# A change to a kernel

A Trainium2 kernel in raw Bass. Each change is traced through the code before it is run; then its result is given, and at the end why.

## The inputs

From the reference program:

~~~python
D_MODEL = 1024
BATCH = 1
SEQ = 512
DEPTH = 2
DEC_BATCH = 1
DEC_SEQ = 32
PAST_LEN = 256
CHUNK = 64
Q_BLOCK = 128
HEAD_DIM = 64
N_DIFF_HEADS = D_MODEL // 256
N_SB_HEADS = D_MODEL // 128
N_FOX_HEADS = D_MODEL // HEAD_DIM
DIFF_W = N_DIFF_HEADS * 2 * HEAD_DIM
SB_W = N_SB_HEADS * HEAD_DIM
FOX_W = N_FOX_HEADS * HEAD_DIM
ROPE_DIM = HEAD_DIM // 4
ROPE_THETA = 500000.0
N_EXPERTS = 16
N_GROUPS = 4
EXPERTS_PER_GROUP = N_EXPERTS // N_GROUPS
TOP_K = 2
D_EXPERT = D_MODEL // 2
N_EVEN = (DEPTH + 1) // 2
N_ODD = DEPTH // 2
FORGET_BIAS_INIT = 3.0
EPS = 1e-6
kernel_name = 'hybrid_stream_diff_sb_fox_moe_step'
_drawn_inputs = setup_inputs
def setup_inputs(seed: int = 0) -> dict:
    key = jax.random.key(seed)
    ks = iter(jax.random.split(key, 40))
    def nrm(shape, scale=1.0):
        return jax.random.normal(next(ks), shape, jnp.float32) * scale
    D = D_MODEL
    return {
        'x_prompt': nrm((BATCH, SEQ, D)),
        'x_sample': nrm((DEC_BATCH, DEC_SEQ, D)),
        'c_prompt': nrm((BATCH, D)),
        'c_sample': nrm((DEC_BATCH, D)),
        'cache_diff_k': nrm((N_EVEN, DEC_BATCH, PAST_LEN, N_DIFF_HEADS, 2 * HEAD_DIM)),
        'cache_diff_v': nrm((N_EVEN, DEC_BATCH, PAST_LEN, N_DIFF_HEADS, 2 * HEAD_DIM)),
        'cache_sb_k': nrm((N_EVEN, DEC_BATCH, PAST_LEN, N_SB_HEADS, HEAD_DIM)),
        'cache_sb_v': nrm((N_EVEN, DEC_BATCH, PAST_LEN, N_SB_HEADS, HEAD_DIM)),
        'cache_fox_k': nrm((N_ODD, DEC_BATCH, PAST_LEN, N_FOX_HEADS, HEAD_DIM)),
        'cache_fox_v': nrm((N_ODD, DEC_BATCH, PAST_LEN, N_FOX_HEADS, HEAD_DIM)),
        'cache_fox_logf': jax.nn.log_sigmoid(FORGET_BIAS_INIT + nrm((N_ODD, DEC_BATCH, PAST_LEN, N_FOX_HEADS))),
        'w_ada': nrm((DEPTH, D, 6 * D), 0.5 * D ** -0.5),
        'b_ada': nrm((DEPTH, 6 * D), 0.02),
        'norm_mix': 1.0 + nrm((DEPTH, D), 0.02),
        'norm_ffn': 1.0 + nrm((DEPTH, D), 0.02),
        'w_in_even': nrm((N_EVEN, D, 3 * DIFF_W + 3 * SB_W), D ** -0.5),
        'w_out_even': nrm((N_EVEN, DIFF_W + SB_W, D), (DIFF_W + SB_W) ** -0.5),
        'diff_lq1': nrm((N_EVEN, HEAD_DIM), 0.1),
        'diff_lk1': nrm((N_EVEN, HEAD_DIM), 0.1),
        'diff_lq2': nrm((N_EVEN, HEAD_DIM), 0.1),
        'diff_lk2': nrm((N_EVEN, HEAD_DIM), 0.1),
        'diff_subln': 1.0 + nrm((N_EVEN, 2 * HEAD_DIM), 0.02),
        'w_in_odd': nrm((N_ODD, D, 3 * FOX_W + N_FOX_HEADS), D ** -0.5),
        'b_forget': FORGET_BIAS_INIT + nrm((N_ODD, N_FOX_HEADS), 0.1),
        'w_out_odd': nrm((N_ODD, FOX_W, D), FOX_W ** -0.5),
        'w_router': nrm((D, N_EXPERTS), D ** -0.5),
        'b_router': nrm((N_EXPERTS,), 0.01),
        'w_gate': nrm((DEPTH, N_EXPERTS, D, D_EXPERT), D ** -0.5),
        'w_up': nrm((DEPTH, N_EXPERTS, D, D_EXPERT), D ** -0.5),
        'w_down': nrm((DEPTH, N_EXPERTS, D_EXPERT, D), D_EXPERT ** -0.5),
        'norm_final': 1.0 + nrm((D,), 0.02),
    }
def setup_inputs(seed=0):
    import zlib
    import numpy as np
    out = dict(_drawn_inputs(seed))
    spreads = {}
    factors = {}
    for name, (base, spread) in spreads.items():
        noise = np.random.default_rng([zlib.crc32(name.encode()), seed]).standard_normal(out[name].shape)
        drawn = base * np.exp(spread * noise) if base else spread * noise
        out[name] = __import__('jax').numpy.asarray(drawn.astype(out[name].dtype))
    for name, factor in factors.items():
        out[name] = (out[name] * factor).astype(out[name].dtype)
    return out
~~~

## The kernel

This version passes the check below. Parts that the changes do not touch are left out, as marked.

~~~python
from contextlib import ExitStack
import numpy as np
import concourse.bass as bass
from concourse import mybir
F32 = mybir.dt.float32
F32R = mybir.dt.float32r
BF16 = mybir.dt.bfloat16
I32 = mybir.dt.int32
ALU = mybir.AluOpType
ACT = mybir.ActivationFunctionType
X = mybir.AxisListType.X
P = 128
D = 1024
KD = D // P
# ... lines 15 to 19 left out
N_DIFF, N_SB, N_FOX = D // 256, D // 128, D // HD
QKV = 3 * D
CB = 512
NE, NG, EPG = 16, 4, 4
DE = D // 2
KE = DE // P
EPS = 1e-6
NEG = -1e30
LAM_INIT = 0.8 - 0.6
# ... lines 29 to 38 left out
    def __init__(self, eng, sem, base=0):
        self.eng, self.sem, self.base, self.n = eng, sem, base, 0
# ... lines 41 to 48 left out
def encoder_step(nc, a, out, rope_dram):
    ctx = ExitStack()
    with ctx:
        def sb(name, shape, dt=F32):
            return ctx.enter_context(nc.sbuf_tensor(name, shape, dt))
        def sems(prefix, *names):
            return {n: ctx.enter_context(nc.semaphore(f"{prefix}_{n}")) for n in names}
# ... lines 56 to 61 left out
        def r32(ap):
            return bass.AP(tensor=rounded[ap.tensor.name], offset=ap.offset, ap=ap.ap)
# ... lines 64 to 70 left out
        arena = sb_both("arena", [P, TILES * QKV])
        ring = sb_both("ring", [P, 3, KD * CB])
# ... lines 73 to 99 left out
        lam = sb("lam", [P, 8])
# ... lines 101 to 103 left out
        wf = sb_both("wf", [P, 2, 256])
# ... lines 105 to 116 left out
        gates = sb("gates", [P, 2, TILES])
        bank = [ctx.enter_context(nc.psum_tensor(f"bank{i}", [P, 512], F32)) for i in range(8)]
# ... lines 119 to 125 stand in the diff
            phase_no[name] += 1
            eng.drain()
            eng.sem_inc(g["phase"], 1)
            eng.wait_ge(g["phase"], 4 * phase_no[name])
        def settle(eng):
            eng.sem_inc(g["settled"], 1)
        block = ctx.enter_context(nc.Block())
# ... lines 133 to 139 stand in the diff
            PH[n] = 4 * (i + 1)
        def setup_pool(pool):
# ... lines 142 to 154 left out
            pool.memset(silu_c[:, :, :], 0.0).then_inc(g["const"], 1)
            pool.wait_ge(g["const"], 1)
# ... lines 157 to 200 left out
        def rest_sync(sp):
            rest = [
                (wr[:, :, :], a["w_router"].rearrange("(k p) e -> p k e", p=P)),
                (br[:, :], a["b_router"].partition_broadcast(P)),
                (wf[:, 1, 0:P].rearrange("p (k e) -> p k e", e=N_FOX), a["w_in_odd"][0, :, QKV:QKV + N_FOX].rearrange("(k p) e -> p k e", p=P)),
                (bf_t[:, :], a["b_forget"].rearrange("a h -> h a")),
            ]
            for dst, src in rest:
                sp.dma_start(dst, src).then_inc(g["load_rest"], 16)
            sp.dma_start(rope[:, 0:NT, :, :].rearrange("p t a b -> p t (a b)"),
                         rope_dram[0:SEQ, :].rearrange("(t p) c -> p t c", p=P)).then_inc(g["load_rope"], 16)
            sp.dma_start(rope[0:DEC, NT, :, :].rearrange("p a b -> p (a b)"),
                         rope_dram[SEQ:TOK, :]).then_inc(g["load_rope"], 16)
            sp.dma_start(logf[:, 4:6, :], a["cache_fox_logf"][0, 0].rearrange("(t p) h -> p t h", p=P)).then_inc(g["load_rope"], 16)
        AD = sems("ada", "w0", "w1", "bias", "mv", "row", "spread", "shift", "stored", "mix", "ffn", "out")
# ... lines 216 to 227 left out
        def ada_store_before(sp, l, c, b):
            sp.wait_ge(AD["row"], c)
            sp.dma_start(mod_rows[l, :, bass.ds((b - 1) * CB, CB)], ada_row[:, :]).then_inc(AD["stored"], 16)
# ... lines 231 to 234 left out
        def ada_matvec(pe, c, acc):
            for h in range(2):
# ... lines 237 to 239 left out
                last.then_inc(AD["mv"], 1)
# ... lines 241 to 245 left out
        def ada_add(dve, c, acc):
            dve.wait_ge(AD["mv"], 2 * c + 2)
            dve.wait_ge(AD["bias"], 16 * c + 16)
            ada_rows(dve, ada_row, acc).then_inc(AD["row"], 1)
        def mod_load(sp, l, v, dst, sem):
# ... lines 251 to 274 stand in the diff
            norm_load(sp, l)
        def norm_load(sp, l):
            sp.dma_start(normg, a["norm_mix"][l, :].partition_broadcast(P)).then_inc(AD["mix"], 16)
        def out_load(sp, l):
# ... lines 279 to 281 left out
            sp.dma_start(normg, a["norm_ffn"][l, :].partition_broadcast(P)).then_inc(AD["ffn"], 16)
            mod_load(sp, l, 5, bc[:, G2], "ffn")
        def ada_pe(pe):
            pe.sem_inc(AD["w0"], 48)
            pe.sem_inc(AD["w1"], 48)
            for c in range(4):
# ... lines 288 to 301 stand in the diff
            pe.wait_ge(AD["row"], c + 1)
            if c >= 2:
                pe.wait_ge(AD["shift"], 2 * c - 2)
            for grp in range(2):
# ... lines 306 to 308 left out
                nc.tensor.matmul(spread_bank(c, grp)[0:n, :], ident[0:2, grp:grp + 1].to_broadcast([2, n]), pre_row[:, CB * c:CB * c + CB],
                                 start=True, stop=True).then_inc(AD["spread"], 1)
        def ada_act(act):
            act.preload_act_table_set("natural_log_exp_and_others")
            act.wait_ge(g["load_x"], 32)
            for j in range(TILES):
                row_rstd(act, 0, j)
            for c in range(2):
                for grp in range(2):
# ... lines 318 to 326 stand in the diff
                    n = (P, DEC)[grp]
                    dve.wait_ge(AD["spread"], 2 * c + grp + 1)
                    cc = slice(CB * (c - 2), CB * (c - 1))
                    ins = dve.scalar_tensor_tensor(out=mod1[0:n, 1, grp, cc], in0=spread_bank(c, grp)[0:n, :], scalar=1.0,
# ... lines 331 to 346 stand in the diff
        NORM_NO = {"norm_mix0": 0, "norm_ffn0": 1, "norm_mix1": 2, "norm_ffn1": 3}
# ... lines 348 to 354 left out
        def row_rstd(act, o, j, summed=None):
            s, t = NORM, TILE_ORDER[j]
# ... lines 357 to 364 left out
            act.activation(z, ss[0:r, t:t + 1], ACT.Ln, scale=1.0 / D, bias=eps[0:r, :]).then_inc(s["self"], 1)
# ... lines 366 to 406 left out
                dve.tensor_copy(sample_T[:, 4 * half:4 * half + 4, :], row_turned(0, half)).then_inc(s["smp"], 1)
        def row_pool(pool, l):
            s, o = NORM, 2 * l
            for flat in (hT_flat, hT2_flat):
                pool.tensor_copy(r32(flat[:, KD * TOK:HT_LEN]), ones[:, 0:P - DEC])
            for j in (0, 2, 4):
                t = TILE_ORDER[j]
                r = rows(t)
                pool.wait_ge(s["scaled"], TILES * o + j + 1)
                pool.tensor_tensor(h_rows[0:r, t, :], h_rows[0:r, t, :], scale_shift(f"norm_mix{l}", t)[1],
                                   ALU.add).then_inc(s["shifted"], 1)
# ... lines 418 to 465 left out
        NB, BW = 8, 3 * P
        UNITS = NB * TILES
        DIFF_UNITS = N_DIFF * TILES
        SAMPLE = SEQ
        FU = sems("fu", "raw0", "raw1", "hi", "lo", "mm", "smp", "ev_a", "ev_v", "ev_s")
# ... lines 471 to 479 left out
        def fuse_load(sp, l, b):
            g_b = NB * l + b
            if b >= 1:
                sp.wait_ge(FU["lo"], 4 * g_b)
                sp.wait_ge(FU["smp"], g_b)
            if l == 1:
                w = a["w_in_odd"][0][:, 0:QKV].rearrange("(k p) (s c) -> p k s c", p=P, s=3)
                c0 = P * b
            else:
                w = a["w_in_even"][0][:, 3 * CB * (b // N_DIFF):3 * CB * (b // N_DIFF + 1)].rearrange("(k p) (s c) -> p k s c", p=P, s=3)
                c0 = P * (b % N_DIFF)
            for h in range(2):
                dst = fu_raw[:, 4 * BW * h:4 * BW * (h + 1)].rearrange("p (k s c) -> p k s c", k=4, s=3)
                for k in range(4):
                    sp.dma_start(dst[:, k, :, :], w[:, 4 * h + k, :, c0:c0 + P]).then_inc(FU[f"raw{h}"], 16)
# ... lines 495 to 501 left out
        def fuse_low(dve, l, b, q):
            dve.wait_ge(FU["hi"], 4 * (NB * l + b) + q + 1)
            c = slice(2 * BW * q, 2 * BW * (q + 1))
            dve.tensor_tensor(r32(fu_lo[b % 2][:, c]), fu_raw[:, c], f32(fu_hi[b % 2][:, c]), ALU.subtract).then_inc(FU["lo"], 1)
        def fuse_product(pe, l, n, k0, k1):
# ... lines 507 to 514 left out
            hi, lo = r32(by_row(fu_hi[b % 2])), r32(by_row(fu_lo[b % 2]))
# ... lines 516 to 588 left out
        F0 = sems("f0", "past0", "past1", "lam", "rope_self", "roped", "tr", "tr_ev", "o_ev")
        DF = sems("df", "s", "m", "e", "self_v", "w", "pt", "pt_ev", "pv", "sq", "ss", "self_a", "rs", "normed")
        SB = sems("sb", "z", "self_a", "e", "sp", "r", "tri", "w", "pv")
# ... lines 592 to 636 left out
        def even_pool(pool):
            heads = lambda n: a["cache_" + n][0, 0].rearrange("(t p) h d -> p t (h d)", p=P)
            def past(i):
# ... lines 640 to 646 left out
                pool.dma_start(f0_pk[i % 2], heads(n + "_k")[:, :, c0:c0 + P]).then_inc(F0[f"past{i % 2}"], 16)
                pool.dma_start(f0_pv[i % 2], heads(n + "_v")[:, :, c0:c0 + P]).then_inc(F0[f"past{i % 2}"], 16)
            def store(b):
                prompt_rows_out(pool, b)
                sample_rows_out(pool, b)
                if b < N_DIFF:
                    pool.wait_ge(F0["roped"], 2 * b + 2)
# ... lines 654 to 661 left out
            def running(v):
                m, t = v // TILES, v % TILES
                s, j = f0_p[v % 2], NT - 1 - t
                pool.wait_ge(SB["sp"], 2 * v + 2)
                if t == 0 and m >= 1:
                    pool.wait_ge(SB["tri"], 2 * (v - 1))
                pool.tensor_copy(sb_r[:, :, P * j:P * j + P], s[:, :, 0:P]).then_inc(SB["r"], 1)
                if t >= 1:
# ... lines 670 to 677 stand in the diff
            for i in range(NB):
                store(i)
                if 1 <= i < NB - 1:
                    past(i + 1)
# ... lines 682 to 688 stand in the diff
                    pe.wait_ge(DF["pt_ev"], u + 1)
                else:
                    pe.wait_ge(SB["w"], 2 * (u - DIFF_UNITS) + 2)
            def turn_q_k(i):
                if i >= 1:
                    unit_free(TILES * i - 2)
                if i < N_DIFF:
                    pe.wait_ge(F0["roped"], 2 * i + 1)
                else:
                    prompt_rows_out(pe, i)
                for n in range(2):
                    transpose_to(fx_bank(TILES * i, n), [(fu_rows[i % 2][:, t, P * n:P * n + P], P) for t in range(NT)],
                                 P).then_inc(F0["tr"], 1)
            def turn_rest(i):
                if i < N_DIFF:
                    pe.wait_ge(F0["roped"], 2 * i + 2)
                else:
                    sample_rows_out(pe, i)
                pe.wait_ge(F0[f"past{i % 2}"], 32 * (i // 2) + 32)
# ... lines 708 to 751 left out
            def diff_values(u):
# ... lines 753 to 766 left out
                last.then_inc(DF["pv"], 1)
            def sb_logits(u):
# ... lines 769 to 774 left out
                for h in range(2):
# ... lines 776 to 782 stand in the diff
                        nc.tensor.matmul(fx_bank(u, h)[:, DEC * n:DEC * n + DEC], f0_kT[half, P * (6 - n):P * (7 - n)],
                                         f0_qT[half, SEQ:TOK], start=n == 0, stop=False, skip_group_check=True)
                for h in range(2):
                    nc.tensor.matmul(fx_bank(u, h)[:, 0:DEC], ident_b[:, :], strict_b[:, 0:DEC], start=False, stop=True,
                                     skip_group_check=True).then_inc(SB["z"], 1)
            def sb_later(u):
                v, t = u - DIFF_UNITS, u % TILES
                m, j = v // TILES, NT - 1 - t
                n = SEQ - P * j if t < NT else 3 * DEC
                for h in range(2):
                    b, s = fx_bank(u, h), f0_p[v % 2][:, h, :]
                    pe.wait_ge(SB["sp"], 2 * v + h + 1)
# ... lines 795 to 802 left out
                    elif t >= 1:
                        pe.wait_ge(SB["r"], 5 * m + SB_R[t - 1])
# ... lines 805 to 836 left out
            def norm_sum(m):
                pe.wait_ge(DF["sq"], m + 1)
                if m < N_DIFF:
                    pe.wait_ge(F0["tr_ev"], 3 * (m + N_DIFF) + 3)
# ... lines 841 to 850 left out
            for u in range(UNITS):
                i, t = u // TILES, u % TILES
                n = u + TILES + 1
                if t == NT:
# ... lines 855 to 860 left out
                    else:
                        out_product(pe, 0, 0, 0, OUT_KS[0][2:6])
                    fuse_product(pe, 0, n, 5, 7)
                    values(u)
                    if i == NB - 1:
                        out_product(pe, 0, 1, 0, OUT_KS[0][0:6])
                    if i + 1 < NB:
                        first(u + 1)
                    fuse_product(pe, 0, n, 7, KD)
                else:
# ... lines 871 to 886 left out
                    elif t == 0:
                        norm_sum(i - N_DIFF)
                    elif t == 1 and i == NB - 1:
                        norm_sum(N_DIFF)
                    elif t == 2:
# ... lines 892 to 894 left out
                            pe.wait_ge(AD["row"], ada_chunk(i, 0) + 1)
# ... lines 896 to 902 stand in the diff
                r, n = rows(t), nkeys(t)
                if u >= 2:
                    act.wait_ge(DF["pt"], u - 1)
                for c in range(2):
                    o = 8 * (u % 2) + c
                    act.wait_ge(DF["m"], 2 * u + c + 1)
                    act.activation(f0_p[u % 2][0:r, c, 0:n], fx_bank(u, c)[0:r, 0:n], ACT.Exp, scale=1.0,
                                   bias=small[0:r, o:o + 1], accum_out=small[0:r, o + 2:o + 3]).then_inc(DF["e"], 1)
            def diff_turned(u):
# ... lines 912 to 914 left out
                if u >= 1:
                    act.wait_ge(DF["pv"], u)
                if t < NT:
                    act.activation(f0_pt[0][:, 0:r * n], fx_bank(u, 0)[:, 0:r * n], ACT.Copy).then_inc(DF["pt_ev"], 1)
                else:
                    act.activation(f0_pt[0][:, 0:2 * r], fx_bank(u, 0)[:, 0:2 * r], ACT.Copy)
                    act.activation(f0_pt[0][0:DEC, 2 * r:3 * r], fx_bank(u, 0)[0:DEC, 2 * r:3 * r],
                                   ACT.Copy).then_inc(DF["pt_ev"], 1)
# ... lines 923 to 965 left out
            def q_out(i):
                act.wait_ge(F0["tr"], 3 * i + 1)
                if i >= 1:
                    scores_done(i)
                act.activation(f0_qT[:, 0:SEQ], fx_bank(TILES * i, 0)[:, :], ACT.Copy, scale=HD ** -0.5).then_inc(F0["tr_ev"], 1)
            def late_out(i):
                act.wait_ge(F0["tr"], 3 * i + 3)
                act.activation(f0_kT[:, SEQ:SEQ + PAST + DEC], bank[7][:, 0:PAST + DEC], ACT.Copy)
                act.activation(f0_qT[:, SEQ:TOK], bank[7][:, PAST + DEC:PAST + 2 * DEC], ACT.Copy,
                               scale=HD ** -0.5).then_inc(F0["tr_ev"], 1)
            def norm_square(m):
                if m < N_DIFF:
                    act.wait_ge(F0["o_ev"], 2 * m + 1)
                    if m >= 1:
                        act.wait_ge(DF["normed"], m)
                    act.activation(df_sq, mixT[:, m, 0:SEQ], ACT.Square).then_inc(DF["sq"], 1)
                else:
                    act.wait_ge(F0["o_ev"], 2 * N_DIFF)
                    act.activation(df_sq_s.rearrange("p (h c) -> p h c", c=DEC), mixT[:, 0:N_DIFF, SEQ:TOK], ACT.Square).then_inc(DF["sq"], 1)
            def norm_scale(m):
                z, n = (df_sq, SEQ) if m < N_DIFF else (df_sq_s, P)
                act.wait_ge(DF["ss"], m + 1)
                act.activation(z, bank[7][:, 0:n], ACT.Ln, scale=1.0 / P, bias=eps[:, :]).then_inc(DF["self_a"], 1)
# ... lines 989 to 995 stand in the diff
            row_high(act, 0, 1)
# ... lines 997 to 1001 left out
            fuse_rows_act(act, 0, 2)
# ... lines 1003 to 1008 stand in the diff
                i, t = u // TILES, u % TILES
# ... lines 1010 to 1014 left out
                if t < NT:
# ... lines 1016 to 1023 left out
                    elif t == 1:
                        norm_scale(i - N_DIFF)
                    elif t == 2 and i == NB - 1:
# ... lines 1027 to 1030 left out
                else:
                    if i + 1 < NB:
                        q_out(i + 1)
                    second(u)
                    if i + 1 < NB:
# ... lines 1036 to 1042 stand in the diff
                r, n = rows(t), nkeys(t)
                for c in range(2):
# ... lines 1045 to 1047 left out
            def diff_weights(u):
# ... lines 1049 to 1053 left out
                dve.tensor_scalar(small[0:r, o + 5:o + 6], small[0:r, o + 5:o + 6], lam[0:r, 2:3], None, ALU.mult)
# ... lines 1055 to 1057 left out
            def sb_soft(u):
                v, t = u - DIFF_UNITS, u % TILES
                n = P * (t + 1) if t < NT else 3 * DEC
                for h in range(2):
                    s = f0_p[v % 2][:, h, 0:n]
                    dve.wait_ge(SB["e"], 2 * v + h + 1)
                    dve.scalar_tensor_tensor(out=s, in0=fx_bank(u, h)[:, 0:n], scalar=0.0, in1=s, op0=ALU.max,
                                             op1=ALU.add).then_inc(SB["sp"], 1)
# ... lines 1066 to 1090 left out
            def k_out(i):
                dve.wait_ge(F0["tr"], 3 * i + 2)
                if i >= 1:
                    if i - 1 < N_DIFF:
                        dve.wait_ge(DF["s"], 2 * TILES * i)
                    else:
                        dve.wait_ge(SB["z"], 2 * TILES * (i - N_DIFF))
                dve.tensor_copy(f0_kT[:, 0:SEQ], fx_bank(TILES * i, 1)[:, :]).then_inc(F0["tr_ev"], 1)
            def mixed(i, late):
                u = TILES * i + (TILES if late else NT)
                if i < N_DIFF:
                    dve.wait_ge(DF["pv"], u)
                else:
                    dve.wait_ge(SB["pv"], u - DIFF_UNITS)
                if late:
                    dve.tensor_copy(mixT[:, i, SEQ:TOK], bank[6][:, 0:DEC]).then_inc(F0["o_ev"], 1)
                else:
                    dve.tensor_copy(mixT[:, i, 0:SEQ], bank[6][:, :]).then_inc(F0["o_ev"], 1)
            def norm_apply(m):
# ... lines 1110 to 1114 left out
                dve.scalar_tensor_tensor(out=o, in0=o, scalar=subg[:, :], in1=z, op0=ALU.mult, op1=ALU.mult).then_inc(DF["normed"], 1)
            lk = Link(dve, DF["self_v"])
            rl = Link(dve, F0["rope_self"])
# ... lines 1118 to 1128 stand in the diff
            row_shift(dve, 0, 3)
            row_low(dve, 0, 1)
            row_scale(dve, 0, 4)
            row_low(dve, 0, 2)
            row_low(dve, 0, 3)
            fuse_rows_dve(dve, 0, 1)
# ... lines 1135 to 1144 stand in the diff
                i, t = u // TILES, u % TILES
                fuse_rows_dve(dve, 0, u + TILES)
# ... lines 1147 to 1150 left out
                if t < NT:
                    if is_diff(u + 1):
                        diff_maxima(u + 1)
                    if i + 2 < NB:
                        fuse_low(dve, 0, i + 2, t)
# ... lines 1156 to 1162 left out
                    elif t == 3 and i == NB - 1:
# ... lines 1164 to 1167 left out
                else:
# ... lines 1169 to 1172 left out
                    if i + 1 < NB:
                        k_out(i + 1)
# ... lines 1175 to 1181 stand in the diff
        FG_DVE = {"biased": 1, "logf": 2, "second": 3, "rest": 4, "first": 5}
        FX = sems("fx", "past0", "past1", "tr", "tr_ev", "s", "m", "e", "p", "pt", "pt_ev", "pv", "o_ev", "self_v")
# ... lines 1184 to 1195 left out
        def fox_sync(sp):
            ck = a["cache_fox_k"][0, 0].rearrange("(t p) h d -> p t (h d)", p=P)
            cv = a["cache_fox_v"][0, 0].rearrange("(t p) h d -> p t (h d)", p=P)
            def past(i):
                if i >= 2:
                    sp.wait_ge(FX["tr"], 3 * (i - 2) + 3)
                    sp.wait_ge(FX["pv"], TILES * (i - 1))
# ... lines 1203 to 1215 left out
            sp.wait_ge(NORM["shift_v"], 6)
# ... lines 1217 to 1222 left out
            for i in range(NB):
                store(i)
                if i + 2 < NB:
                    fuse_load(sp, 1, i + 2)
# ... lines 1227 to 1235 left out
            ada_store_before(sp, 1, 24, 12)
        def fox_pool(pool):
# ... lines 1238 to 1244 stand in the diff
                for k in range(KD):
                    w_hi, w_lo = (r32(wf[:, i, N_FOX * k:N_FOX * k + P]) for i in range(2))
                    for acc, c0, c1 in ((bank[7], 0, SEQ), (bank[6], SEQ, TOK)):
                        r_hi, r_lo = r32(hT[:, k, c0:c1]), r32(hT2[:, k, c0:c1])
                        last = split_product(acc[:, 0:c1 - c0], w_hi, w_lo, r_hi, r_lo, k == 0, k == KD - 1)
                last.then_inc(FG["pe"], 1)
                pe.wait_ge(g["load_rope"], 48)
# ... lines 1252 to 1333 left out
            for u in range(UNITS):
                i, t = u // TILES, u % TILES
                n = u + TILES + 1
                if t == NT:
# ... lines 1338 to 1343 left out
                    else:
                        out_product(pe, 1, 0, 0, OUT_KS[1][4:6])
                    fuse_product(pe, 1, n, 5, 7)
                    values(u)
                    if i == NB - 1:
                        out_product(pe, 1, 1, 0, OUT_KS[1][0:6])
                    if i + 1 < NB:
                        scores(u + 1)
                    fuse_product(pe, 1, n, 7, KD)
                else:
                    scores(u + 1)
# ... lines 1355 to 1364 left out
                    if i == NB - 1 and t == NT - 1:
                        out_product(pe, 1, 0, 0, OUT_KS[1][0:4])
                    values(u)
                    if t == 1:
# ... lines 1369 to 1375 stand in the diff
                r, n = rows(t), nkeys(t)
                if u >= 2:
                    act.wait_ge(FX["pt"], 2 * (u - 2) + 2)
                for h in range(2):
                    c = 4 * (u % 2) + h
                    act.wait_ge(FX["m"], 2 * u + h + 1)
                    act.activation(fx_p[u % 2][h][0:r, 0:n], fx_bank(u, h)[0:r, 0:n], ACT.Exp, scale=1.0,
                                   bias=small[0:r, c:c + 1], accum_out=small[0:r, c + 2:c + 3]).then_inc(FX["e"], 1)
            def turned(u):
                t = u % TILES
                r, n = rows(t), len(key_tiles(t))
                if u >= 1:
                    act.wait_ge(FX["pv"], u)
                for h in range(2):
                    act.wait_ge(FX["pt"], 2 * u + h + 1)
                    if t < NT:
                        act.activation(fx_pt[h][:, 0:r * n], fx_bank(u, h)[:, 0:r * n], ACT.Copy).then_inc(FX["pt_ev"], 1)
                    else:
                        act.activation(fx_pt[h][:, 0:2 * r], fx_bank(u, h)[:, 0:2 * r], ACT.Copy)
                        act.activation(fx_pt[h][0:DEC, 2 * r:3 * r], fx_bank(u, h)[0:DEC, 2 * r:3 * r],
                                       ACT.Copy).then_inc(FX["pt_ev"], 1)
# ... lines 1397 to 1435 left out
            act.activation(d3_b[64:64 + N_FOX, :], fg_res, ACT.Copy).then_inc(FG["act"], 1)
            act.wait_ge(FG["pe"], FG_PE["turned"])
            act.activation(logf[:, 0:NT, :], bank[4][:, 0:NT * N_FOX].rearrange("p (t h) -> p t h", h=N_FOX), ACT.Copy)
            act.activation(logf[0:DEC, 6, :], bank[4][0:DEC, NT * N_FOX:TILES * N_FOX], ACT.Copy).then_inc(FG["act"], 1)
            for u in range(UNITS):
# ... lines 1441 to 1454 left out
                else:
                    if i + 1 < NB:
                        q_out(i + 1)
# ... lines 1458 to 1464 stand in the diff
                r, n = rows(t), nkeys(t)
# ... lines 1466 to 1469 left out
            def normed(u):
# ... lines 1471 to 1484 left out
            def mixed(i, late):
                dve.wait_ge(FX["pv"], TILES * i + (TILES if late else NT))
                if late:
                    dve.tensor_copy(mixT[:, i, SEQ:TOK], bank[6][:, 0:DEC]).then_inc(FX["o_ev"], 1)
                else:
                    dve.tensor_copy(mixT[:, i, 0:SEQ], bank[6][:, :]).then_inc(FX["o_ev"], 1)
# ... lines 1491 to 1516 left out
            dve.wait_ge(g["load_rest"], 64)
# ... lines 1518 to 1521 left out
            fuse_low(dve, 1, 1, 2)
            fuse_low(dve, 1, 1, 3)
            fuse_rows_dve(dve, 1, 3)
            dve.wait_ge(FG["act"], FG_ACT["log"])
            dve.scalar_tensor_tensor(out=fg_logf, in0=fg_y, scalar=0.0, in1=fg_e, op0=ALU.min, op1=ALU.subtract).then_inc(FG["dve"], 1)
            dve.wait_ge(FG["dve"], FG_DVE["logf"])
            lk.do(dve.tensor_copy(fg_late[:, PAST:PAST + DEC], fg_logf[:, SEQ:TOK]))
            dve.tensor_tensor_scan(fg_cum[:, 0:SEQ], ones[0:N_FOX, 0:1].to_broadcast([N_FOX, SEQ]), fg_logf[:, 0:SEQ], 0.0,
# ... lines 1530 to 1536 stand in the diff
            dve.wait_ge(FG["dve"], FG_DVE["second"])
            dve.tensor_tensor(fg_res, fg_res, d2_b[0:N_FOX, :], ALU.subtract).then_inc(FG["dve"], 1)
# ... lines 1539 to 1541 left out
            for u in range(UNITS):
                i, t = u // TILES, u % TILES
                fuse_rows_dve(dve, 1, u + TILES)
                if t == 0:
                    if i >= 1:
                        mixed(i - 1, True)
                    normed(u)
                if t < NT:
                    maxima(u + 1)
                    if i + 2 < NB:
                        fuse_low(dve, 1, i + 2, t)
                    if t == 3:
                        ada_add(dve, i + 16, bank[7])
                    normed(u + 1)
# ... lines 1556 to 1558 left out
                else:
                    mixed(i, False)
                    if i + 1 < NB:
# ... lines 1562 to 1568 stand in the diff
        OUT_TILES = (0, NT, 1, 2, 3)
        OUT_POOL = (0, 1, 2)
        W0, MIX, W1 = ([(c, q) for q in range(4)] for c in ("w0", "mix", "w1"))
        OUT_PIECES = (W0 + [MIX[2], MIX[0], MIX[1], MIX[3]] + W1, W0 + MIX + W1)
        def out_piece(piece):
# ... lines 1574 to 1577 left out
            n, cc = (0 if c == "w0" else 1), slice(2 * CB * q, 2 * CB * (q + 1))
            return out_hi[n][:, cc], ring[:, 1 - n, cc], ring[:, 1 - n, cc]
        def out_split(l, *pieces):
            return 12 * l + max(OUT_PIECES[l].index(v) for v in pieces) + 1
        def out_load_block(sp, l, n):
            sp.wait_ge(FU["mm"], NT * NB * (l + 1))
            sp.dma_start(ring[:, 1 - n, :].rearrange("p (k c) -> p k c", k=KD),
                         a["w_out_even" if l == 0 else "w_out_odd"][0][:, CB * n:CB * n + CB].rearrange("(k p) c -> p k c", p=P)
                         ).then_inc(OUT[f"w{n}"], 16)
        def out_high(act, l, i):
            c, q = OUT_PIECES[l][i]
# ... lines 1589 to 1596 stand in the diff
        def out_low(dve, l, i):
# ... lines 1598 to 1603 stand in the diff
            if j >= 2:
                pe.wait_ge(OUT["ev"], 10 * l + 2 * (j - 2) + n + 1)
            for k in ks:
                if j == 0:
                    pe.wait_ge(OUT["lo"], out_split(l, (f"w{n}", k // 2), ("mix", k // 2)))
                elif j == 1:
                    pe.wait_ge(OUT["lo"], out_split(l, (f"w{n}", k // 2), *(MIX if k >= 6 else MIX[0:3])))
                last = split_product(bank[2 * n + j % 2][:, :], tile_cols(hT2_flat, k, t), tile_cols(hT_flat, k, t),
                                     hi[:, k, :], lo[:, k, :], k == OUT_KS[l][0], k == KD - 1)
            if ks[-1] == KD - 1:
                last.then_inc(OUT["mm"], 1)
        OUT_KS = ((4, 5, 0, 1, 2, 3, 6, 7), (0, 1, 2, 3, 4, 5, 6, 7))
        def kv_stored(eng, l):
            for n in range(2):
                eng.wait_ge(out_sems[f"kv{l}_{n}"], 16 * 2 * NB)
        def out_pe(pe, l):
            s, o = NORM, 2 * l + 1
            name = f"norm_ffn{l}"
            def turn(j):
# ... lines 1623 to 1631 left out
                for half in range(2):
                    for k in range(4):
                        d0 = P * (4 * half + k)
                        last = nc.tensor.transpose(bank[4 + half][:, P * k:P * k + r], h_rows[0:r, t, d0:d0 + P], ident[0:r, 0:r])
                    last.then_inc(s["tr"], 1)
            for j in range(2):
                out_product(pe, l, j, 0, OUT_KS[l][6:])
            out_product(pe, l, 0, 1, OUT_KS[l])
            for j in range(1, TILES):
                if j >= 2:
                    out_product(pe, l, j, 0, OUT_KS[l])
                    router_logits(pe, name, j - 2)
                out_product(pe, l, j, 1, OUT_KS[l])
# ... lines 1645 to 1648 left out
            phase_end("pe", pe)
        def out_act(act, l):
            s, o = NORM, 2 * l + 1
            act.preload_act_table_set("natural_log_exp_and_others")
            act.activation(r32(hT2_flat[:, KD * TOK:HT_LEN]), ones[:, 0:P - DEC], ACT.Copy)
            for i in range(7, 12):
                out_high(act, l, i)
            def evacuate(j):
                act.wait_ge(s["tr"], 10 * o + 2 * j + 1)
                act.activation(hT[:, 0:4, cols(OUT_TILES[j])], turned(j, 0), ACT.Copy).then_inc(s["ev_a"], 1)
            for j, t in enumerate(OUT_TILES):
                r = rows(t)
                z = rstd[0:r, t:t + 1]
                act.wait_ge(OUT["add"], 5 * l + j + 1)
# ... lines 1663 to 1696 left out
                dve.tensor_tensor(x[0:r, t, :], x[0:r, t, :], tmp[0:r, :], ALU.add).then_inc(OUT["add"], 1)
# ... lines 1698 to 1989 left out
        def moe_pe(pe, l):
# ... lines 1991 to 2005 left out
            def gate_or_up(c, n):
# ... lines 2007 to 2013 left out
                hi, lo = (r32(v[c].rearrange("p (k c) -> p k c", k=KD)) for v in (m_high, m_low))
# ... lines 2015 to 2027 left out
            def down_before(n, last_down=False):
                pe.wait_ge(s["al"], n)
                hi, lo = (r32(v[slab_of("d", last_down)].rearrange("p (k c) -> p k c", k=KE)) for v in (m_high, m_low))
# ... lines 2031 to 2212 left out
        def final_dve(dve):
            dve.wait_ge(AD["mix"], 96 + 16)
            combine(dve, 1, 0)
            for j, t in enumerate(TILE_ORDER):
# ... lines 2217 to 2219 left out
                dve.wait_ge(NORM["rstd"], 4 * TILES + j + 1)
                dve.scalar_tensor_tensor(out=h_rows[0:r, t, :], in0=x[0:r, t, :], scalar=rstd[0:r, t:t + 1],
                                         in1=nf[0:r, :], op0=ALU.mult, op1=ALU.mult).then_inc(NORM["scaled"], 1)
            phase_end("dve", dve)
        def final_sync(sp):
            for j, t in enumerate(TILE_ORDER):
                sp.wait_ge(NORM["scaled"], 4 * TILES + j + 1)
# ... lines 2227 to 2232 left out
        def _(sp):
            setup_sync(sp)
            ada_sync(sp)
            for l in range(2):
                if l == 0:
# ... lines 2238 to 2244 stand in the diff
            final_sync(sp)
        @block.tensor
        def _(pe):
            phase_end("pe", pe)
# ... lines 2249 to 2282 left out
                moe_dve(dve, l)
            final_dve(dve)
# ... lines 2285 to 2291 stand in the diff
                else:
# ... lines 2293 to 2296 left out
            phase_end("pool", pool)
_INS = ["x_prompt", "x_sample", "c_prompt", "c_sample", "cache_diff_k", "cache_diff_v", "cache_sb_k", "cache_sb_v",
        "cache_fox_k", "cache_fox_v", "cache_fox_logf", "w_ada", "b_ada", "norm_mix", "norm_ffn", "w_in_even",
# ... lines 2300 to 2333 left out
~~~

## The check

Each version is built for the chip and then run in the instruction-level simulator with its race detector on. The run must end, and the outputs must be finite and agree with the reference within bounds. A version can fail by a data race, a semaphore race, a deadlock, NaN or inf, wrong values, a read of memory that it has not written, or a refusal by the build. The simulator fills memory that was never written with NaN and refuses most reads of bytes that still belong to an earlier tile.

## Change 1, to the kernel above

~~~diff
--- before.py
+++ after.py
@@ -119,7 +119,7 @@
         hT = hT_flat[:, 0:KD * TOK].rearrange("p (k c) -> p k c", k=KD)
         hT2_flat = work[:, 0:HT_LEN]
         hT2 = hT2_flat[:, 0:KD * TOK].rearrange("p (k c) -> p k c", k=KD)
-        g = sems("g", "settled", "phase", "const", "load_x", "load_small", "load_rest", "load_rope", "pre_w", "setup")
+        g = sems("g", "settled", "phase", "const", "load_x", "load_small", "load_rest", "load_rope", "pre_w2", "pre_w3", "wf", "setup")
         out_sems = sems("out", "kv0_0", "kv0_1", "kv1_0", "kv1_1", "y")
         phase_no = {"pe": 0, "act": 0, "dve": 0, "pool": 0}
         def phase_end(name, eng):
@@ -133,7 +133,6 @@
         PH = {}
         order = ["setup"]
         for l in range(2):
-            order += ([f"ada{l}"] if l == 0 else []) + ["even" if l == 0 else "fox"]
             order += [f"out{l}", f"route{l}", f"moe{l}"]
         order += ["final"]
         for i, n in enumerate(order):
@@ -251,24 +250,19 @@
             for grp in range(2):
                 n = (P, DEC)[grp]
                 sp.dma_start(dst[0:n, grp, :], mod_rows[l, grp, D * v:D * v + D].partition_broadcast(n)).then_inc(AD[sem], 16)
-        pre_w = [ring[:, c % 3, :].rearrange("p (k c) -> p k c", k=KD) for c in range(4)]
+        pre_w = [v.rearrange("p (k c) -> p k c", k=KD) for v in (ring[:, 0, :], ring[:, 1, :], ring[:, 2, :], arena[:, 5120:9216])]
         pre_row = arena[0:2, 0:4 * CB]
         def ada_sync(sp):
-            for c in range(4):
-                if c == 3:
-                    sp.wait_ge(AD["mv"], 2)
-                sp.dma_start(pre_w[c], a["w_ada"][0, :, CB * c:CB * c + CB].rearrange("(p k) c -> p k c", k=KD)
-                             ).then_inc(AD[f"w{c % 2}"] if c < 2 else g["pre_w"], 16)
+            sp.dma_start(pre_row, a["b_ada"][0, 0:4 * CB].partition_broadcast(2)).then_inc(AD["bias"], 64)
+            for c, sem in enumerate((AD["w0"], AD["w1"], g["pre_w2"], g["pre_w3"])):
+                sp.dma_start(pre_w[c], a["w_ada"][0, :, CB * c:CB * c + CB].rearrange("(p k) c -> p k c", k=KD)).then_inc(sem, 16)
                 if c == 1:
                     sp.dma_start(x[:, 0:NT, :], a["x_prompt"][0].rearrange("(t p) d -> p t d", p=P)).then_inc(g["load_x"], 16)
                     sp.dma_start(x[0:DEC, NT, :], a["x_sample"][0]).then_inc(g["load_x"], 16)
-                if c == 2:
-                    sp.dma_start(pre_row, a["b_ada"][0, 0:4 * CB].partition_broadcast(2)).then_inc(AD["bias"], 64)
-                    norm_load(sp, 0)
-                    rest_sync(sp)
-                    sp.wait_ge(g["pre_w"], 16)
+            norm_load(sp, 0)
+            fuse_load(sp, 0, 0)
+            rest_sync(sp)
             sp.sem_inc(AD["stored"], 64)
-            fuse_load(sp, 0, 0)
         def mix_load(sp, l):
             mod_load(sp, l, 0, mod1[:, 0], "mix")
             mod_load(sp, l, 1, mod1[:, 1], "mix")
@@ -288,14 +282,13 @@
                 if c < 2:
                     pe.wait_ge(AD[f"w{c}"], 64)
                 else:
-                    pe.wait_ge(g["pre_w"], 16 * (c - 1))
+                    pe.wait_ge(g[f"pre_w{c}"], 16)
                 for k in range(KD):
                     last = ada_products(bank[c], pre_w[c][:, k, :], k, k == 0, k == KD - 1)
                 last.then_inc(AD["mv"], 2)
                 if c >= 1:
                     ada_spread(pe, c - 1)
             ada_spread(pe, 3)
-            phase_end("pe", pe)
         def spread_bank(c, grp):
             return bank[4 + (2 * c + grp) % 4]
         def ada_spread(pe, c):
@@ -318,9 +311,9 @@
                     n = (P, DEC)[grp]
                     act.wait_ge(AD["spread"], 2 * c + grp + 1)
                     act.activation(mod1[0:n, 0, grp, CB * c:CB * c + CB], spread_bank(c, grp)[0:n, :], ACT.Copy).then_inc(AD["shift"], 1)
+        def gate_weights_high(act):
             act.wait_ge(g["load_rest"], 64)
-            act.activation(r32(wf[:, 0, :]), wf[:, 1, :], ACT.Copy).then_inc(g["const"], 1)
-            phase_end("act", act)
+            act.activation(r32(wf[:, 0, :]), wf[:, 1, :], ACT.Copy).then_inc(g["wf"], 1)
         def ada_dve(dve):
             def gain(c):
                 for grp in range(2):
@@ -331,16 +324,22 @@
                                                    in1=normg[0:n, cc], op0=ALU.add, op1=ALU.mult)
                     if c == 3:
                         ins.then_inc(NORM["gain"], 1)
-            for c in range(4):
+            def chunk_row(c):
                 dve.wait_ge(AD["mv"], 2 * c + 2)
                 dve.wait_ge(AD["bias"], 64)
                 ada_rows(dve, pre_row[:, CB * c:CB * c + CB], bank[c]).then_inc(AD["row"], 1)
+            chunk_row(0)
+            chunk_row(1)
+            chunk_row(2)
+            chunk_row(3)
             dve.wait_ge(AD["mix"], 16)
             gain(2)
+            fuse_low(dve, 0, 0, 0)
+            fuse_low(dve, 0, 0, 1)
             gain(3)
-            dve.wait_ge(g["const"], 2)
+        def gate_weights_low(dve):
+            dve.wait_ge(g["wf"], 1)
             dve.tensor_tensor(r32(wf[:, 1, :]), wf[:, 1, :], f32(wf[:, 0, :]), ALU.subtract)
-            phase_end("dve", dve)
         h_rows = arena[:, 0:TILES * D].rearrange("p (t d) -> p t d", d=D)
         junk = arena[:, 14336:15360]
         NORM = sems("norm", "square", "rstd", "scaled", "shifted", "tr", "ev_a", "ev_v", "self", "gain", "shift_v", "smp")
@@ -670,8 +669,8 @@
                     pool.wait_ge(SB["tri"], 2 * v + 2)
                     pool.tensor_tensor(sb_r[:, :, P * (j + 1):SEQ], sb_r[:, :, P * (j + 1):SEQ], s[:, :, P:SEQ - P * j],
                                        ALU.add).then_inc(SB["r"], 1)
+            row_pool(pool, 0)
             pool.memset(f0_kT[:, SEQ + PAST + DEC:7 * P], 0.0).then_inc(g["const"], 1)
-            row_pool(pool, 0)
             pool.wait_ge(NORM["gain"], 2)
             past(0)
             past(1)
@@ -682,7 +681,6 @@
                 if i >= N_DIFF:
                     for t in range(3):
                         running(TILES * (i - N_DIFF) + t)
-            phase_end("pool", pool)
         def even_pe(pe):
             def unit_free(u):
                 if is_diff(u):
@@ -776,7 +774,7 @@
                     nc.tensor.matmul(fx_bank(u, h)[:, 0:P], ident_b[:, :], strict_b[:, :], start=False, stop=True,
                                      skip_group_check=True).then_inc(SB["z"], 1)
             def sb_logits_sample(u):
-                pe.wait_ge(g["const"], 3)
+                pe.wait_ge(g["const"], 2)
                 for n in range(3):
                     for h in range(2):
                         half = slice(HD * h, HD * h + HD)
@@ -896,7 +894,6 @@
                         ada_matvec(pe, ada_chunk(i, 1), bank[7])
                     if t < NT - 1:
                         fuse_product(pe, 0, n, 6, KD)
-            phase_end("pe", pe)
         def even_act(act):
             def diff_probs(u):
                 t = u % TILES
@@ -989,7 +986,7 @@
                 act.wait_ge(DF["self_a"], m + 1)
                 act.activation(z, z, ACT.Exp, scale=-0.5).then_inc(DF["rs"], 1)
             act.activation(lam[:, 0:2], lam[:, 0:2], ACT.Exp).then_inc(F0["lam"], 1)
-            act.preload_act_table_set("natural_log_exp_and_others")
+            act.wait_ge(AD["mv"], 6)
             for q in range(4):
                 fuse_high(act, 0, 0, q)
             row_high(act, 0, 0)
@@ -1003,6 +1000,7 @@
             for q in range(4):
                 fuse_high(act, 0, 1, q)
             sample_rows(act, 0, 1, sample_bank(1))
+            gate_weights_high(act)
             q_out(0)
             late_out(0)
             for u in range(UNITS):
@@ -1036,7 +1034,6 @@
                         late_out(i + 1)
                     if N_DIFF - 1 <= i < NB - 1:
                         norm_square(i + 1 - N_DIFF)
-            phase_end("act", act)
         def even_dve(dve):
             def diff_maxima(u):
                 t = u % TILES
@@ -1118,11 +1115,9 @@
             row_scale(dve, 0, 0)
             row_scale(dve, 0, 1)
             row_shift(dve, 0, 1)
-            for q in range(4):
-                fuse_low(dve, 0, 0, q)
-            dve.wait_ge(F0["lam"], 1)
-            dve.tensor_scalar(lam[:, 2:3], lam[:, 1:2], lam[:, 0:1], -LAM_INIT, ALU.subtract, ALU.add)
             row_scale(dve, 0, 2)
+            fuse_low(dve, 0, 0, 2)
+            fuse_low(dve, 0, 0, 3)
             row_sample(dve, 0)
             row_low(dve, 0, 0)
             row_scale(dve, 0, 3)
@@ -1135,10 +1130,13 @@
             row_low(dve, 0, 4)
             for q in range(4):
                 fuse_low(dve, 0, 1, q)
+            dve.wait_ge(F0["lam"], 1)
+            dve.tensor_scalar(lam[:, 2:3], lam[:, 1:2], lam[:, 0:1], -LAM_INIT, ALU.subtract, ALU.add)
             dve.wait_ge(g["load_rope"], 48)
             fuse_rows_dve(dve, 0, 3)
             rope_prompt(0)
             rope_sample(0)
+            gate_weights_low(dve)
             k_out(0)
             diff_maxima(0)
             for u in range(UNITS):
@@ -1175,7 +1173,6 @@
                         if is_diff(u + 1):
                             diff_maxima(u + 1)
             mixed(NB - 1, True)
-            phase_end("dve", dve)
         FG = sems("fg", "pe", "act", "dve", "self_a")
         FG_PE = {"logits": 1, "past": 2, "turned": 3}
         FG_ACT = {"log": 1, "second": 2, "third": 3, "rows": 4}
@@ -1238,7 +1235,6 @@
             row_pool(pool, 1)
             pool.wait_ge(CO["acc"], TILES)
             pool.memset(d3_b[:, :], 0.0).then_inc(g["const"], 1)
-            phase_end("pool", pool)
         def fox_pe(pe):
             def gate_logits():
                 sample_rows_out(pe, NB)
@@ -1369,7 +1365,6 @@
                         ada_matvec(pe, i + 16, bank[7])
                     if t < NT - 1:
                         fuse_product(pe, 1, n, 6, KD)
-            phase_end("pe", pe)
         def fox_act(act):
             def probs(u):
                 t = u % TILES
@@ -1458,7 +1453,6 @@
                     turned(u)
                     if i + 1 < NB:
                         late_out(i + 1)
-            phase_end("act", act)
         def fox_dve(dve):
             def maxima(u):
                 t = u % TILES
@@ -1530,7 +1524,7 @@
                                    ALU.mult, ALU.subtract)
             lk.do(dve.tensor_tensor_scan(fg_cum[:, SEQ:SEQ + PAST + DEC], ones[0:N_FOX, 0:1].to_broadcast([N_FOX, PAST + DEC]),
                                          fg_late, 0.0, ALU.mult, ALU.subtract))
-            dve.wait_ge(g["const"], 4)
+            dve.wait_ge(g["const"], 3)
             lk.do(dve.tensor_copy(d3_b[0:N_FOX, :], fg_cum))
             lk.do(dve.tensor_tensor(fg_res, fg_cum, d3_b[0:N_FOX, :], ALU.subtract))
             dve.tensor_copy(d2_b[0:N_FOX, :], fg_res).then_inc(FG["dve"], 1)
@@ -1562,7 +1556,6 @@
                         k_out(i + 1)
                         maxima(u + 1)
             mixed(NB - 1, True)
-            phase_end("dve", dve)
         OUT = sems("outp", "w0", "w1", "hi", "lo", "mm", "ev", "add")
         out_hi = [ring[:, 2, :], arena[:, 5120:5120 + KD * CB]]
         o_tmp = [arena[:, 10240 + D * i:10240 + D * (i + 1)] for i in range(2)]
@@ -1589,8 +1582,10 @@
             hi, low, whole = out_piece((c, q))
             if c != "mix":
                 act.wait_ge(OUT[c], 16 * l + 16)
-            elif q < 3:
-                act.wait_ge((F0, FX)[l]["o_ev"], 2 * (NB - 2))
+                if c == "w1":
+                    mixer_values(act, l)
+            else:
+                act.wait_ge((F0, FX)[l]["o_ev"], 2 * (NB - 2 if q < 3 else NB))
                 if l == 0 and q < 2:
                     act.wait_ge(DF["normed"], N_DIFF + 1)
             act.activation(r32(hi), whole, ACT.Copy).then_inc(OUT["hi"], 1)
@@ -1598,6 +1593,11 @@
             hi, low, whole = out_piece(OUT_PIECES[l][i])
             dve.wait_ge(OUT["hi"], 12 * l + i + 1)
             dve.tensor_tensor(r32(low), whole, f32(hi), ALU.subtract).then_inc(OUT["lo"], 1)
+        def mixer_values(eng, l):
+            if l == 0:
+                eng.wait_ge(SB["pv"], UNITS - DIFF_UNITS)
+            else:
+                eng.wait_ge(FX["pv"], UNITS)
         def out_product(pe, l, j, n, ks):
             t = OUT_TILES[j]
             hi, lo = (r32(v.rearrange("p (k c) -> p k c", k=KD)) for v in (out_hi[n], ring[:, 1 - n, :]))
@@ -2238,7 +2238,11 @@
                     even_sync(sp)
                 else:
                     fox_sync(sp)
-                sp.wait_ge(g["phase"], PH["even" if l == 0 else "fox"])
+                sp.wait_ge(FU["lo"], 4 * NB * (l + 1))
+                sp.wait_ge(FU["smp"], NB * (l + 1))
+                mixer_values(sp, l)
+                if l == 0:
+                    sp.wait_ge(DF["normed"], N_DIFF + 1)
                 sp.wait_ge(AD["stored"], 16 * (16 if l == 0 else 24))
                 out_load(sp, l)
                 moe_sync(sp, l)
@@ -2285,7 +2289,6 @@
         @block.gpsimd
         def _(pool):
             setup_pool(pool)
-            phase_end("pool", pool)
             for l in range(2):
                 if l == 0:
                     even_pool(pool)
~~~

### Trace

1. Hunks in order.
   - `g`: `pre_w` becomes `pre_w2`, `pre_w3`; `wf` is added.
   - `order` loses ada0, even and fox.
   - `pre_w[3]` moves from ring slot 0 to `arena[:, 5120:9216]`. `ada_sync` issues `pre_row` first, drops its waits, and issues `fuse_load(sp, 0, 0)` before `rest_sync`.
   - `ada_pe`, `ada_act`, `ada_dve` lose `phase_end`. The wf split becomes `gate_weights_high/low`, signalled by `g["wf"]`. Two `fuse_low` calls go between the gains.
   - `row_pool` goes before the `f0_kT` memset; const counts 3, 4 become 2, 3.
   - even and fox lose `phase_end` on all four engines; pool loses the one after `setup_pool`.
   - `even_act` swaps a table preload for `AD["mv"] >= 6`. `even_dve` reorders `lam` and the lows.
   - `out_high`: w1 waits `mixer_values`; mix q=3 waits `o_ev` 16.
   - sp replaces its PH wait by FU, pv and normed waits.

2. Phase counts. PE, ACT and DVE each lose three calls (ada, even, fox), and pool loses three (block, even, fox). `order` loses three names, so `wait_ge(g["phase"], 4 * phase_no[name])` stays balanced, with setup at 4 and out0 at 8. No hang comes from here.

3. Weight chunks. c=0 and 1 wait 48+16=64 on w0 and w1; c=2 and 3 wait 16 on their own semaphores. `mv` reads 2, 4, 6, 8. Ring slots 0 to 2 are last read at c=2, so `act.wait_ge(AD["mv"], 6)` covers all of the ring before `fuse_high` writes; `fuse_low` follows through FU hi. The exact placement of `fu_hi` and `fu_raw` is in lines left out.

4. Does anything overwrite `pre_w[3]` while chunk 3 is multiplied? `past(0)` waits gain 2; gain(3) waits spread 7 and 8, which PE issues after mv 8. The memset of `f0_kT` now follows `row_pool`, whose waits on `scaled` come after gain(3) on DVE. Both are ordered by those waits.

5. `pre_row` overlaps `h_rows` on partitions 0 and 1. `row_scale` runs on DVE after gain(3), hence after spread 8, the last read of `pre_row`. For `mod1` shift values, ACT reaches shift 4, PE waits for 4 before spread c=3, and DVE and pool follow; that chain is complete. Gain values written on DVE and read by `row_scale` on DVE lost a drain between them. The Trainium skill's VectorE page says program order does not make such a read safe; `row_scale`'s waits are in lines left out, though `NORM["gain"]` is incremented there.

6. Does DVE's early `fuse_low(dve, 0, 0, 0)` deadlock? It needs FU hi 1 from ACT, which needs mv 6 and the raw DMA. PE's spread 3 needs row 4 (already issued by DVE) and shift 4. There is no cycle. `load_rest` 64 has no blocked producer, and wf runs ACT, then `g["wf"]` 1, then DVE in place.

7. Const: silu 1, `f0_kT` 2, `d3_b` 3, all from pool in order. The waits `2` and `3` match.

8. Barrier removed at the end of even, PSUM. PE out_product uses `bank[2 * n + j % 2]`. Readers of unit 39's score banks finish before values(39), which waits SB w 40 (2*19+2) or, for fox, the turned copies. Bank 6 is read by `mixed(NB - 1, True)` on DVE before `out_dve`. The printed lines show no collision.

9. Barrier removed at the end of even, arena. w1 high goes to `arena[:, 5120:9216]`; `mixer_values` waits SB pv 20 (UNITS 40 minus DIFF_UNITS 20) or FX pv 40, the last value product. The `normed` 5 wait for mix q<2 precedes it on ACT. sp's waits on lo 32, smp 8, pv and normed match their totals per layer.

10. Barrier removed at the end of even, `hT2`/`hT`. Piece index 7 is mix q=3 in both layers, done by `for i in range(7, 12)` in `out_act`. Its high half is what PE reads from `hT2_flat` for k = 6 and 7, its low half from `hT_flat`. The old barrier held it until PE had finished even; now ACT waits only `o_ev` 2*NB=16. Who can still read chunks 6 and 7 on PE?

11. At u=39, i=7, t=NT, the PE order is `values(u)` (pv reaches its last value), then `out_product(pe, 0, 1, 0, OUT_KS[0][0:6])`, k = 4, 5, 0, 1, 2, 3. With j=1, t = OUT_TILES[1] = NT, the 32-row sample tile. The output is `bank[2 * n + j % 2][:, :]`, all 128 partitions, so `tile_cols(hT2_flat, k, t)` must supply 128 columns. The pad agrees: `flat[:, KD * TOK:HT_LEN]` takes `ones[:, 0:P - DEC]`, 96 columns, and 7*544+512+128 = 4448 = 8*544+96.

12. At k=5 the columns are therefore 5*544+512 = 3232 to 3360, and chunk 6 starts at 3264. Columns 3264 to 3359, the first 96 of chunk 6, are read from both `hT2_flat` and `hT_flat`. They feed only unused output rows, so the values do no harm, but the access is real. The wait there is `MIX if k >= 6 else MIX[0:3]`, which covers chunks 0 to 5 and says nothing about mix q=3.

13. Does anything order that read against the new write? ACT's mix 3 waits o_ev 16, set by DVE `mixed(7, True)`, which waits pv 20. That pv increment is attached to the last matmul of values(39), before the out_product. Nothing that ACT waits for follows k=5: `OUT["mm"]` is not waited on, and sp's waits also stop at pv. DVE's `out_low` for index 7 waits only OUT hi 8, then writes the low half in `hT`. In the other direction, PE's wait is OUT lo 7 for layer 0, which precedes piece 7. So read and write of chunk 6 are unordered both ways.

14. Layer 1 repeats it: `out_product(pe, 1, 1, 0, OUT_KS[1][0:6])` ends with k=5 after `values(u)`, and mix 3 waits FX o_ev 16 only. The ACT tail write at `KD * TOK` is read only at k=7, after OUT lo of mix 3, so it is ordered.

15. Weighing: the start-up overlap is closed by mv 6, gain 2 and the moved memset. The end-of-mixer overlap leaves PE's padded read at k=5 of the sample tile against ACT's and DVE's writes of chunk 6, in `hT2` and `hT`, with no semaphore between them. It holds on every schedule as a missing order, so the race detector should report it in layer 0 first. Values would probably stay right, since only rows beyond 32 are touched. The forecast is a data race.

Verdict before the run: it fails with a data race (chance of passing: 13 in 100).

### Result

The version failed with a data race.

~~~text
RaceCondition: Single-core race (core 0)
READ(arena) without proper synchronization with prior op WRITE(arena) which is DVE instruction #25, but this READ is only synchronized with DVE instructions through #23.
Prior Instruction I-9765 : DVE TensorScalarPtr wait:S[ada_spread]>=6 out=[dt.float32@arena_set+13312:[[15360, 32], [1, 512]]] in=[dt.float32@bank5_set:[[512, 32], [1, 512]], 1, dt.float32@arena_set+9216:[[15360, 32], [1, 512]]] op0=AluOpType.add reverse0=False op1=AluOpType.mult reverse1=False apply_transpose=False is_tensor_scalar_addr=False is_scalar_tensor_tensor=True is_tensor_tensor_scan=False negate_second_output=False 
Current Instruction I-9775 : DVE TensorScalarPtr wait:S[norm_rstd]>=1 out=[dt.float32@arena_set+4096:[[15360, 32], [1, 1024]]] in=[dt.float32@x_set+4096:[[5120, 32], [1, 1024]], dt.float32@rstd_set+4:[[8, 32], [1, 1]], dt.float32@arena_set+13312:[[15360, 32], [1, 1024]]] op0=AluOpType.mult reverse0=False op1=AluOpType.mult reverse1=False apply_transpose=False is_tensor_scalar_addr=False is_scalar_tensor_tensor=True is_tensor_tensor_scan=False negate_second_output=False  update:S[norm_scaled]++1
~~~

## Trying a fix

Step 5 found it: I-9765 is `gain(2)` for the sample rows (`ada_spread` 6), and I-9775 reads that gain with only `norm_rstd` 1 awaited. A wait for `NORM["gain"]` 2 restores the drain's order. Steps 12 to 14 name another removed barrier's victim, the k=5 overread; it is mended too.

~~~diff
--- before.py
+++ after.py
@@ -338,4 +338,5 @@
             fuse_low(dve, 0, 0, 1)
             gain(3)
+            dve.wait_ge(NORM["gain"], 2)
         def gate_weights_low(dve):
             dve.wait_ge(g["wf"], 1)
@@ -1608,5 +1609,5 @@
                     pe.wait_ge(OUT["lo"], out_split(l, (f"w{n}", k // 2), ("mix", k // 2)))
                 elif j == 1:
-                    pe.wait_ge(OUT["lo"], out_split(l, (f"w{n}", k // 2), *(MIX if k >= 6 else MIX[0:3])))
+                    pe.wait_ge(OUT["lo"], out_split(l, (f"w{n}", k // 2), *(MIX if k >= 5 else MIX[0:3])))
                 last = split_product(bank[2 * n + j % 2][:, :], tile_cols(hT2_flat, k, t), tile_cols(hT_flat, k, t),
                                      hi[:, k, :], lo[:, k, :], k == OUT_KS[l][0], k == KD - 1)
~~~

Both `gain(3)` instructions carry the increments and follow `gain(2)` on DVE, so count 2 covers every gain before `row_scale`. At k=5 PE now waits for both halves of mix 3, which need only the earlier `pv`; PE would reach that wait soon afterwards anyway, so no cycle appears. The remaining risk is another race at a removed barrier, in left-out lines. Chance of passing: 62 in 100.

The patched version passed the check.

The pass confirms the wait on `NORM["gain"]`; the patched version was not run on a chip. No run tested the `k >= 5` hunk alone, so its need rests on the recount, and that recount infers what `tile_cols` and the mix case of `out_piece` address, which are in lines left out. The patch cures the fault and keeps the removed barriers removed. In layer 0, k=5 comes second, so products 0 to 3 wait too. "need only the earlier `pv`" is too narrow: piece 7 follows pieces 0 to 6 and waits `o_ev` 16.

## Why change 1 failed

Program order does not make a same-engine read-after-write safe, as the Trainium skill's VectorE page states. Before the change, `phase_end("dve", dve)` at the end of `ada_dve` drained and waited between the two. The skill's PSUM page calls VectorE's queue strict FIFO, so a count raised by `gain(3)` also covers `gain(2)`.

Chip harm is unclear. The VectorE page measured stale reads between consecutive ops and says one intervening op removed them. Here two `fuse_low` and two `gain(3)` instructions stand between the named pair. The upper 512 columns, written by `gain(3)` just before, are closer to the measured case; not run.

The trace in hindsight. The forecast was right, but the trace reached it through another pair than the reported one. Step 5 named the true place ("lost a drain between them") and left it on unprinted `row_scale` waits.

Step 15 is false: "the start-up overlap is closed by mv 6, gain 2 and the moved memset". The gain 2 wait is the pool's; DVE had none. Also false there: "report it in layer 0 first"; the DVE pair came first.

Steps 10 to 14 recount correctly (3232 to 3360 against 3264). No run reported that overlap.

To carry over. When a change deletes a drain-and-wait barrier, list, beside the pairs across engines, the same-engine write-then-read pairs it stood between, and require for each a wait or an explicit drain on that engine that covers the writer; a wait by another engine on the writer's semaphore counts only if the reading engine then waits for a signal that the other engine gives after it.
